# A change to a kernel

A Trainium2 kernel in raw Bass for eight cores. Each change is traced through the code before it is run; then its result is given, and at the end why.

## The inputs

From the reference program:

~~~python
D_MODEL = 2048
BATCH = 8
SEQ = 2048
DEPTH = 2
HEAD_DIM = 128
MIX_HEADS = D_MODEL // HEAD_DIM
MLA_HEADS = MIX_HEADS // 2
NSA_HEADS = MIX_HEADS // 4
MOBA_HEADS = MIX_HEADS - MLA_HEADS - NSA_HEADS
MIX_WIDTH = (MLA_HEADS + NSA_HEADS + MOBA_HEADS) * HEAD_DIM
ROPE_THETA = 500000.0
PARTIAL_ROT = HEAD_DIM // 4
QBLK = 128
MLA_Q_RANK = 512
MLA_KV_RANK = 512
MLA_NOPE = 128
MLA_ROPE = 64
MLA_V = HEAD_DIM
NSA_CMP_LEN = 32
NSA_CMP_STRIDE = 16
NSA_CMP_HIDDEN = HEAD_DIM
NSA_SEL_LEN = 64
NSA_SEL_TOPK = 16
NSA_WINDOW = 512
NSA_FORCE_SCORE = 1.0e4
MOBA_BLOCK = 256
MOBA_TOPK = 3
MOBA_QCHUNK = 64
MEM_LEN = 256
MEM_HEADS = 4
D_FF = 4 * D_MODEL
DEEPNORM_ALPHA = (2 * DEPTH) ** 0.25
DEEPNORM_BETA = (8 * DEPTH) ** -0.25
IN_WIDTH = sum(IN_SPLITS)
kernel_name = 'hybrid_mla_nsa_moba_deepnorm'
def setup_inputs(seed: int = 0) -> dict:
    key = jax.random.key(seed)
    ks = jax.random.split(key, 24)
    L, D = DEPTH, D_MODEL
    f32 = jnp.float32
    def w(k, shape, fan_in, scale=1.0):
        return jax.random.normal(k, shape, f32) * (scale * fan_in ** -0.5)
    def gain(k, shape):
        return 1.0 + 0.02 * jax.random.normal(k, shape, f32)
    def bias(k, shape):
        return 0.02 * jax.random.normal(k, shape, f32)
    return {
        'x': jax.random.normal(ks[0], (BATCH, SEQ, D), f32),
        'mem': jax.random.normal(ks[1], (BATCH, MEM_LEN, D), f32),
        'ln_in_g': gain(ks[2], (D,)),
        'ln_in_b': bias(ks[3], (D,)),
        'w_in': w(ks[4], (L, D, IN_WIDTH), D),
        'mla_q_norm': gain(ks[5], (L, MLA_Q_RANK)),
        'mla_kv_norm': gain(ks[6], (L, MLA_KV_RANK)),
        'mla_w_uq': w(ks[7], (L, MLA_Q_RANK, MLA_HEADS * (MLA_NOPE + MLA_ROPE)), MLA_Q_RANK),
        'mla_w_ukv': w(ks[8], (L, MLA_KV_RANK, MLA_HEADS * (MLA_NOPE + MLA_V)), MLA_KV_RANK),
        'nsa_cmp_w1': w(ks[9], (L, 2, NSA_CMP_LEN * HEAD_DIM, NSA_CMP_HIDDEN), NSA_CMP_LEN * HEAD_DIM),
        'nsa_cmp_w2': w(ks[10], (L, 2, NSA_CMP_HIDDEN, HEAD_DIM), NSA_CMP_HIDDEN),
        'nsa_cmp_pos': 0.1 * jax.random.normal(ks[11], (L, 2, NSA_CMP_LEN, HEAD_DIM), f32),
        'w_out': w(ks[12], (L, MIX_WIDTH, D), MIX_WIDTH, DEEPNORM_BETA),
        'ln1_g': gain(ks[13], (L, D)),
        'ln1_b': bias(ks[14], (L, D)),
        'mem_wq': w(ks[15], (L, D, D), D),
        'mem_wkv': w(ks[16], (L, D, 2 * D), D),
        'mem_wo': w(ks[17], (L, D, D), D, DEEPNORM_BETA),
        'ln2_g': gain(ks[18], (L, D)),
        'ln2_b': bias(ks[19], (L, D)),
        'mlp_w1': w(ks[20], (L, D, D_FF), D),
        'mlp_w2': w(ks[21], (L, D_FF, D), D_FF, DEEPNORM_BETA),
        'ln3_g': gain(ks[22], (L, D)),
        'ln3_b': bias(ks[23], (L, D)),
    }
~~~

## The kernel

This version passes the check below. Parts that the changes do not touch are left out, as marked.

~~~python
import ml_dtypes
import numpy as np
import concourse.bass as bass
import concourse.mybir as mybir
from concourse.bass_utils import run_bass_kernel_spmd
F32 = mybir.dt.float32
BF16 = mybir.dt.bfloat16
AF = mybir.ActivationFunctionType
ALU = mybir.AluOpType
AX = mybir.AxisListType
D = 2048
S_ = 2048
NT = 16
# ... lines 14 to 20 left out
class Tk:
    __slots__ = ("w", "r", "excl", "dead")
    def __init__(self, inherit=None):
        self.w = ()
        self.r = dict(inherit) if inherit else {}
        self.excl = False
        self.dead = None
# ... lines 28 to 30 left out
        self.tks = tks
        self.tk = tks[0]
    def __getitem__(self, k):
        return self.h[k]
class Sched:
    def __init__(self, nc):
# ... lines 37 to 44 left out
        self.dsem = {q: [[self._sem(), 0] for _ in range(n)] for q, n in (("sp", 16), ("pool", 16), ("act", 16))}
        self.drr = {q: 0 for q in self.dsem}
        self.total = 0
    def _sem(self):
        self.nsem += 1
        return self.nc.semaphore(f"sm{self.nsem}").__enter__()
# ... lines 51 to 102 left out
    def op(self, eng, fn, reads=(), writes=()):
        todo = self._waits(eng, self._gather(eng, reads, writes, False))
        for tok in todo[:-1]:
            self.e[eng].wait_ge(tok[0], tok[1])
        if todo and eng == "pool":
            self.e[eng].wait_ge(todo[-1][0], todo[-1][1])
        ins = fn(self.e[eng])
        if todo and eng != "pool":
            ins._wait_ge(todo[-1][0], todo[-1][1])
        if self.pcnt[eng] >= 30000:
            self.psem[eng] = self._sem()
            self.pcnt[eng] = 0
        self.pcnt[eng] += 1
        if eng == "pe":
            self.total += 1
        sem = self.psem[eng]
        ins.then_inc(sem, 1)
        tok = (sem, self.pcnt[eng], eng, self._snapshot(eng))
        for t in reads:
            t.r[eng] = tok
        for t in writes:
            t.w = (tok,)
            t.r = {}
        return tok
    def dma(self, q, out, in_, reads=(), writes=(), **kw):
        toks = self._gather(q, reads, writes, True)
        lst = self.dsem[q]
        i = self.drr[q]
        self.drr[q] = (i + 1) % len(lst)
        ent = lst[i]
        if ent[1] > 0:
            toks.append((ent[0], 16 * ent[1], "dma", None))
        for tok in self._waits(q, toks):
            self.e[q].wait_ge(tok[0], tok[1])
        ent[1] += 1
        self.e[q].dma_start(out=out, in_=in_, **kw).then_inc(ent[0], 16)
        tok = (ent[0], 16 * ent[1], "dma", self._snapshot(q))
        for t in reads:
            t.r[("d", ent[0].num)] = tok
        for t in writes:
            t.w = (tok,)
            t.r = {}
        return tok
# ... lines 146 to 162 left out
class Arena:
# ... lines 164 to 167 left out
    def alloc(self, name, shape, dt, at, nsub=1, adopt=None, view=None):
        nb = 4 if dt == F32 else 2
        for s in shape[1:]:
            nb *= s
        lo, hi = at, at + nb
        assert at % 32 == 0 and hi <= SB_SIZE, (name, at, hi)
        inh = {}
        keep = []
        for rec in self.recs:
            rlo, rhi, tks, rname = rec
            if rhi <= lo or rlo >= hi:
                keep.append(rec)
                continue
            for tk in tks:
                if tk.dead is None:
                    tk.dead = f"{rname} overwritten by {name}"
                _merge(inh, tk)
            if rlo < lo or rhi > hi:
                keep.append(rec)
        self.n += 1
        h = view
        if h is None:
            h = self.nc.alloc_sbuf_tensor_at(f"b{self.n}_{name}", list(shape), dt, offset=SB_BASE + at, align_bytes=32)
        tks = [Tk(inh) for _ in range(nsub)]
        if adopt is not None:
            for i, tk in enumerate(tks):
                w = {}
                for src in adopt(i):
                    for tok in src.w:
                        if tok[0].num not in w or w[tok[0].num][1] < tok[1]:
                            w[tok[0].num] = tok
                tk.w = tuple(w.values())
        keep.append((lo, hi, tks, name))
        self.recs = keep
        return Buf(h, tks)
class Rot:
    def __init__(self, bufs):
        self.bufs = bufs
        self.i = 0
    def next(self):
        b = self.bufs[self.i]
        self.i = (self.i + 1) % len(self.bufs)
        return b
# ... lines 211 to 244 left out
def make_consts():
# ... lines 246 to 291 left out
    nb = np.arange(8)
# ... lines 293 to 320 left out
W_SPECS = [("wi_" + n, [DEPTH, 128, 16, SLAB_N[n]]) for n, _ in IN_SLABS] + [
# ... lines 322 to 328 left out
def lay_out(inp):
# ... lines 330 to 356 left out
    for n in ("ln_in_g", "ln_in_b", "ln1_g", "ln1_b", "ln2_g", "ln2_b", "ln3_g", "ln3_b"):
        w[n] = c(inp[n])
    return w
A_H = 0
A_S1 = 65536
A_S2 = 81920
A_KR = 98304
A_NQ = 102400
A_KS = 118784
A_KW = 122880
A_VS = 126976
A_VW = 131104
A_NSM = 135232
A_MQ = 136704
A_MK = 153088
# ... lines 372 to 378 stand in the diff
    A = Arena(nc)
    def din(name, shape, dt=F32):
        return nc.dram_tensor(name, list(shape), dt, kind="ExternalInput").ap()
    def dscr(name, shape, dt):
        return nc.dram_tensor(name, list(shape), dt, kind="Internal").ap()
    x_d = din("x", [S_, D])
    mem_d = din("mem", [256, D])
    W = {n: din(n, s) for n, s in W_SPECS}
    C = {n: din(n, s, dt) for n, s, dt in CONST_SPECS}
    out_d = nc.dram_tensor("out", [S_, D], F32, kind="ExternalOutput").ap()
    hres = [dscr(f"hres{i}", [S_, D], F32) for i in range(3)]
    hres_tk = [[Tk() for _ in range(NT)] for _ in range(3)]
    memt_d = dscr("memt", [128, 2, 16, 128], BF16)
    memt_tk = Tk()
# ... lines 393 to 402 left out
    PS = nc.psum_tensor("ps", [128, 4096], F32).__enter__()
    PB = PS[:, :].bitcast(BF16)
    bank = [Tk() for _ in range(8)]
# ... lines 406 to 408 left out
    def nb(n):
        p = (bpos[0] + n - 1) // n * n % 6
        bpos[0] = (p + n) % 6
        return p
    def bk(i, a=0, b=512):
        return PS[:, i * 512 + a:i * 512 + b]
    def bkb(i, a=0, b=1024):
        return PB[:, i * 1024 + a:i * 1024 + b]
    ca = [A_C]
    def cbuf(name, shape, dt):
        nbytes = (4 if dt == F32 else 2)
        for s in shape[1:]:
            nbytes *= s
        b = A.alloc(name, shape, dt, ca[0])
        ca[0] += (nbytes + 31) // 32 * 32
        return b
    ident = cbuf("ident", [128, 128], BF16)
    tri = cbuf("tri", [128, 128], BF16)
    anti = cbuf("anti", [128, 128], BF16)
    p64 = cbuf("p64", [128, 128], BF16)
    p32 = cbuf("p32", [32, 32], BF16)
    small = cbuf("small", [128, 96], F32)
    small_tk = [Tk() for _ in range(96)]
    small_i = [0]
    accs = Rot([cbuf(f"acc{i}", [128, 128], F32) for i in range(3)])
    ones = cbuf("ones", [128, 128], BF16)
    epsc = cbuf("epsc", [128, 1], F32)
    qg = cbuf("qg", [128, 4], F32)
    kvg = cbuf("kvg", [128, 4], F32)
    cm0 = cbuf("cm0", [128, 256], BF16)
    S.op("dve", lambda e: e.memset(ones[:, :], 1.0), writes=[ones.tk])
# ... lines 440 to 445 stand in the diff
            i = 0
        small_i[0] = i + n
        return small[:, i:i + n], small_tk[i:i + n]
    def mm(out, lhsT, rhs, start, stop, reads, writes):
        tok = S.op("pe", lambda e: e.matmul(out, lhsT, rhs, start=start, stop=stop, skip_group_check=True),
                   reads=reads, writes=writes)
        if casts and S.total >= casts[0][0]:
            k = Tk()
            k.w = (tok,)
            casts.pop(0)[1](k)
# ... lines 456 to 459 left out
    def w2_cast(l, i, after=()):
# ... lines 461 to 465 left out
    def tp(out, in_, reads, writes):
        return S.op("pe", lambda e: e.transpose(out, in_, ident[:, :]), reads=list(reads) + [ident.tk], writes=writes)
    def act(out, in_, func, reads, writes, **kw):
        return S.op("act", lambda e: e.activation(out, in_, func, **kw), reads=reads, writes=writes)
    def cp(eng, out, in_, reads, writes):
        if eng == "act":
            return act(out, in_, AF.Copy, reads, writes)
        return S.op(eng, lambda e: e.tensor_copy(out, in_), reads=reads, writes=writes)
    def tt(out, a, b, op, reads, writes, eng="dve"):
# ... lines 475 to 478 left out
    def stt(out, a, s, b, op0, op1, reads, writes, **kw):
        return S.op("dve", lambda e: e.scalar_tensor_tensor(out=out, in0=a, scalar=s, in1=b, op0=op0, op1=op1, **kw),
                    reads=reads, writes=writes)
# ... lines 482 to 489 left out
    class Slots:
# ... lines 491 to 494 left out
        def at(self, when, fn):
            self.n += 1
            self.q.append((when, self.n, fn))
            self.q.sort(key=lambda e: e[:2])
# ... lines 499 to 502 left out
        def flush(self):
            while self.q:
                self.q.pop(0)[2]()
        def until(self, cond):
            while not cond():
                self.q.pop(0)[2]()
    slots = Slots()
    class LN:
        def __init__(self, g_ap, b_ap, g_at, b_at, hb_ats, dst, dst_tk, hT, evac, space, trbank, spread=False):
            self.g = A.alloc("ln_g", [128, D], F32, g_at)
            self.b = A.alloc("ln_b", [128, D], F32, b_at)
            if spread:
                for v, ap in ((self.g, g_ap), (self.b, b_ap)):
                    S.op("pool", lambda e: e.memset(v[:, :], 0.0), writes=[v.tk])
                    S.dma("sp", v[0:128:32, :], ap.partition_broadcast(4), writes=[v.tk])
            else:
                S.dma("sp", self.g[:, :], g_ap.partition_broadcast(128), writes=[self.g.tk])
# ... lines 520 to 525 stand in the diff
            tok = S.op("dve", lambda e: e.memset(self.acc[:, :], 0.0), reads=[], writes=[self.acc.tk])
# ... lines 527 to 535 stand in the diff
        def square(self, t, y, hf):
            sq, sqk = self.part(t, 4 + hf)
            act(self.junk[:, :], y[:, hf * 1024:(hf + 1) * 1024], AF.Square, [y.tk, sqk], [self.junk.tk, sqk], accum_out=sq)
        def norm(self, t, y, st):
            a0 = t * 8
            s12, sk = sm(2)
            S.op("dve", lambda e: e.tensor_reduce(out=s12, in_=self.acc[:, a0:a0 + 8].rearrange("p (a b) -> p a b", a=2),
                                                  axis=AX.X, op=ALU.add), reads=self.acck[a0:a0 + 8], writes=sk)
            ts(s12, s12, 1.0 / D, None, ALU.mult, None, sk, sk)
            mean = s12[:, 0:1]
            q, qk = sm()
            stt(q, mean, mean, epsc[:, 0:1], ALU.mult, ALU.subtract, sk + [epsc.tk], qk)
            sd, sdk = sm()
            act(sd, q, AF.Sqrt, qk + sk, sdk, scale=-1.0, bias=s12[:, 1:2])
            st["sd"] = (sd, sdk)
            stt(y[:, :], y[:, :], mean, self.g[:, :], ALU.subtract, ALU.mult, [y.tk, self.g.tk] + sk, [y.tk])
        def norm2(self, t, y, st):
            sd, sdk = st["sd"]
            rstd, rk = sm()
            S.op("dve", lambda e: e.reciprocal(rstd, sd), reads=sdk, writes=rk)
            stt(y[:, :], y[:, :], rstd, self.b[:, :], ALU.mult, ALU.add, [y.tk, self.b.tk] + rk, [y.tk])
            dk = [self.dst_tk[t]] if self.dst_tk is not None else []
            S.dma("sp", self.dst[t * 128:(t + 1) * 128, :], y[:, :], reads=[y.tk], writes=dk)
            if self.hT is None:
                st["free"] = True
        def cast(self, t, y, st):
# ... lines 562 to 567 stand in the diff
                tp(bkb(p + j // 8, (j % 8) * 128, (j % 8 + 1) * 128), st["hb"][:, j * 128:(j + 1) * 128],
                   [st["hb"].tk], [bank[p + j // 8]])
            for g2 in range(2):
                if callable(self.hT):
                    o, otk = self.hT(t, g2)
                else:
                    o, otk = self.hT[:, g2 * 8:(g2 + 1) * 8, t * 128:(t + 1) * 128], self.hT.tks[t]
                cp(self.evac, o, bkb(p + g2).rearrange("p (j q) -> p j q", j=8), [bank[p + g2]], [otk])
            st["done"] = True
        def go(self, t, y, after=None):
            st = {"free": False, "done": False}
            w = max(slots.now + 1500, self.next)
            self.next = w + self.space
            slots.at(w, lambda: self.norm(t, y, st))
            slots.at(w + 3000, lambda: self.norm2(t, y, st))
            if self.hT is not None:
# ... lines 584 to 590 stand in the diff
    trot = Rot([4, 6])
    def load_in(l, n, at, after=()):
        b = A.alloc("wi" + n, [128, 16, SLAB_N[n]], BF16, at)
        S.dma("pool", b[:, :, :], W["wi_" + n][l], reads=list(after), writes=[b.tk])
        return b
    def rope(raw, raw_tk, out, out_tk, pb, pb_tk, R, tab, pm, prb, t1, t2):
        mm(PS[0:R, prb * 512:prb * 512 + 512], pm[0:R, 0:R], raw, True, True, [pm.tk, raw_tk], [bank[prb]])
        tt(t1[0:R, :], pb, tab[0:R, 0, :], ALU.mult, [pb_tk, tab.tk], [t1.tk])
        tt(t2[0:R, :], PS[0:R, prb * 512:prb * 512 + 512], tab[0:R, 1, :], ALU.mult, [bank[prb], tab.tk], [t2.tk])
        tt(out, t1[0:R, :], t2[0:R, :], ALU.add, [t1.tk, t2.tk], [out_tk])
    def in_proj(l, hT, wA, wB, ln_in=None):
        T_ = {}
# ... lines 603 to 673 left out
        def compress():
# ... lines 675 to 692 left out
            def part(i):
                src = srcs[i]
                a = mrot.next()
                for ll in range(32):
                    rhs = src[:, ll, 0:127] if ll < 16 else src[:, ll - 16, 1:128]
                    mm(bk(a, 0, 127), cw[i][:, ll, :], rhs, ll == 0, ll == 31, [cw[i].tk, src.tk], [bank[a]])
                b = mrot.next()
                for ll in range(32):
                    mm(bk(b, 0, 1), cw[i][:, ll, :], pos[i][:, ll:ll + 1], ll == 0, ll == 31, [cw[i].tk, pos[i].tk], [bank[b]])
                cc, cck = sm()
                cp("dve", cc, bk(b, 0, 1), [bank[b]], cck)
                X, U = xg[:, 0:127], ug[:, 0:127]
                ts(X, bk(a, 0, 127), cc, None, ALU.add, None, [bank[a]] + cck, [xg.tk])
                tt(U, X, X, ALU.mult, [xg.tk], [ug.tk])
                ts(U, U, 0.0713548162726, 1.5957691216057308, ALU.mult, ALU.add, [ug.tk], [ug.tk])
                tt(U, U, X, ALU.mult, [ug.tk, xg.tk], [ug.tk])
                act(U, U, AF.Sigmoid, [ug.tk], [ug.tk])
                tt(hid[:, 0:127], U, X, ALU.mult, [ug.tk, xg.tk], [hid.tk])
                def fin():
                    o = mrot.next()
                    if i == 0:
                        mm(bk(o, 0, 127), cw2[0][:, :], hid[:, 0:127], True, True, [cw2[0].tk, hid.tk], [bank[o]])
                        cp("dve", kcT[:, 0:127], bk(o, 0, 127), [bank[o]], [kcT.tk])
                    else:
                        mm(PS[0:127, o * 512:o * 512 + 128], hid[:, 0:127], cw2[1][:, :], True, True,
                           [cw2[1].tk, hid.tk], [bank[o]])
                        cp("dve", vca[0:127, 0:128], PS[0:127, o * 512:o * 512 + 128], [bank[o]], [vca.tk])
                return fin
# ... lines 721 to 737 left out
        wG = load_in(l, "G", A_S1)
        tabs = Rot([A.alloc("rtab", [128, 2, 512], F32, A_S0 + 4096 * i) for i in range(2)])
# ... lines 740 to 744 left out
        wH = load_in(l, "H", A_S2)
        mk = A.alloc("mk", [128, 4, S_], BF16, A_MK, nsub=16)
        mks = lambda h: (lambda cs: mk[:, h, cs])
        feat(wG, [(h * 128, mks(h), (lambda c, h=h: mk.tks[h * 4 + c]), True) for h in range(4)], 32, "rope32", p32, tabs)
        flush_pend()
        wI = load_in(l, "I", A_S0)
# ... lines 751 to 759 stand in the diff
            ts(kmf[:, :], kmf[:, :], 1.0 / 256, None, ALU.mult, None, [kmf.tk], [kmf.tk])
            cp("dve", kmh[:, :], kmf[:, :], [kmf.tk], [kmh.tk])
            tt(kmf[:, :], kmf[:, :], kmh[:, :], ALU.subtract, [kmf.tk, kmh.tk], [kmf.tk])
            cp("dve", kml[:, :], kmf[:, :], [kmf.tk], [kml.tk])
        def rms_job(w, g, dst):
            acc = accs.next()
            acck = [Tk() for _ in range(16)]
            tok = S.op("dve", lambda e: e.memset(acc[:, :], 0.0), writes=[acc.tk])
# ... lines 768 to 771 left out
            for t in range(NT):
                b = mrot.next()
                mm16(b, 512, lambda kt: hT[:, kt, t * 128:(t + 1) * 128], lambda kt: w[:, kt, :], [hT.tks[t], w.tk])
# ... lines 775 to 777 left out
                sd, sdk = sm()
                act(sd, ss, AF.Sqrt, [acck[t]], sdk)
                r, rk = sm()
# ... lines 781 to 807 left out
        T_.update(mv=mv, vsw=vsw, gate=gate, ks=ks, kw=kw, nq=nq, kr=kr, kcT=kcT, vca=vca, mq=mq, mk=mk, cq=cq,
                  ckv=ckv, kmh=kmh, kml=kml)
# ... lines 810 to 812 left out
        st = []
# ... lines 814 to 865 left out
    def dense_block(j, ents, k_ap, k_tk, q_ap, q_tk, v_ap, v_tk, scale, final, extra=None, paired=None):
        out = []
        st_ = {"o": None, "first": True}
# ... lines 869 to 874 left out
        for si, e in enumerate(ents):
# ... lines 876 to 879 left out
            def Sf(d, entries=entries):
# ... lines 881 to 891 left out
                xs = [a for a in add if a[3] == d]
# ... lines 893 to 930 left out
    def plain_final(kt, j, ons, evac):
        def final(o, later):
            rv, rk = sm(2)
# ... lines 934 to 952 left out
    def up_gen(T_, w, H, tabs, tmp_at, evac):
# ... lines 954 to 958 left out
        for c in range(4):
# ... lines 960 to 988 left out
            for t in range(4 * c, 4 * c + 4, 2):
                first = True
                b = frot.next()
                for u in range(2):
                    for kt in range(4):
                        mm(bk(b, u * 256, u * 256 + 256), ckv[:, kt, (t + u) * 128:(t + u + 1) * 128], w[:, kt, 640:896],
                           first, kt == 3, krd, [bank[b]])
                        first = False
# ... lines 997 to 1002 left out
    class Fold:
# ... lines 1004 to 1006 left out
        def place(self, mem_at, kv_at, ring_ats, st_ats, evac, fbank):
            self.memT = A.alloc("memT", [128, 2, 16, 128], BF16, mem_at)
            S.dma("sp", self.memT[:, :, :, :], memt_d, reads=[memt_tk], writes=[self.memT.tk])
            self.kv = A.alloc("fkv", [128, 4, 256], BF16, kv_at)
            self.ring = list(ring_ats)
            self.sts = Rot([A.alloc("fst", [128, 1024], BF16, a) for a in st_ats])
            self.evac, self.fbank = evac, fbank
            self.slabs = {}
            self.nl = self.u
        def load(self, last):
            l, u = self.l, self.nl
            if u > last:
                return
            self.nl += 1
            side, h, i = u // 32, u % 32 // 8, u % 8
            at = self.ring[u % len(self.ring)]
            if i < 4:
                b = A.alloc("fw", [128, 16, 128], BF16, at)
                S.dma("pool", b[:, :, :], W["wkv"][l, 16 * side + h * 4 + i], writes=[b.tk])
            else:
                b = A.alloc("fw", [128, 4, 512], BF16, at)
                S.dma("pool", b[:, :, :], W["wo" if side else "wqt"][l, h * 4 + i - 4], writes=[b.tk])
            self.slabs[u] = b
        def gen(self, n):
# ... lines 1031 to 1033 left out
            for _ in range(n):
# ... lines 1035 to 1049 left out
                for hf in range(2):
                    b = self.fbank()
                    if side == 0:
                        first = True
                        for z in range(2):
                            for kt in range(4):
                                mm(bk(b, z * 256, z * 256 + 256), w[:, kt, (hf * 2 + z) * 128:(hf * 2 + z + 1) * 128],
                                   kv[:, kt, :], first, kt == 3, [w.tk, kv.tk], [bank[b]])
                                first = False
# ... lines 1059 to 1075 left out
    def attention(l, T_):
# ... lines 1077 to 1088 left out
        kmh, kml = T_["kmh"], T_["kml"]
# ... lines 1090 to 1098 left out
        def sel_gate():
            first = True
            for T in range(8, 16):
                for h in range(4):
                    col = ((T - 8) * 4 + h) * 8
                    for km in (kmh, kml):
                        mm(bk(MB, col, col + 8), mq[:, h, T * 128:(T + 1) * 128], km[:, h * 8:(h + 1) * 8], first, True,
                           [mq.tks[h * 4 + T // 4], km.tk], [bank[MB]])
                        first = False
# ... lines 1108 to 1192 left out
        fold = Fold(l)
# ... lines 1194 to 1199 left out
        def nsa_final(h, j, gi, acc, ab):
            def final(o, later):
                rv, rk = sm(2)
# ... lines 1203 to 1219 left out
        def cmp_step(j, h0, acc, imp, cm):
# ... lines 1221 to 1229 left out
            def PV(P, later):
# ... lines 1231 to 1235 left out
                rv, rk = sm(4)
# ... lines 1237 to 1301 left out
        after = []
        for j in range(8):
            acc, ab = accs_[j % 2]
# ... lines 1305 to 1346 left out
        wo_slabs = [None] * 4
# ... lines 1348 to 1351 left out
        for p in range(4):
# ... lines 1353 to 1356 left out
            for z in range(2):
# ... lines 1358 to 1360 left out
                def rp(j, lo_=lo_, hi_=hi_):
                    def f(entries, d):
                        r = []
                        for kt, col, q0, n in entries:
                            b_ = col // 512
                            src = lo_ if b_ == 0 else hi_
# ... lines 1367 to 1380 left out
            if p < 3:
# ... lines 1382 to 1384 left out
                fill.add(up_gen(T_, wu, nxt, utabs, u_at, "dve"))
                tot += 112 * 216.0
                if p == 0:
                    fold.place(PBs, PBs + 8192, [PBs + 10240 + 4096 * i for i in range(3)], [PBs + 22528, A_SC + 20544],
                               "dve", frot.next)
                    fill.add(fold.gen(32 - fold.u))
                    tot += (32 - fold.u) * 8 * 216.0
            if p == 0:
                steps[16].prep = lambda: early.update(w=up_load(l, 2, w_at))
            if p == 3:
                load_wout(0, A_S1)
# ... lines 1396 to 1408 stand in the diff
    LG, LB = 102400, 110592
    def load_res(y, src, t):
        S.dma("sp", y[:, :], hres[src][t * 128:(t + 1) * 128, :], reads=[hres_tk[src][t]], writes=[y.tk])
    class Ring:
        def __init__(self, bufs):
            self.bufs = bufs
            self.st = [None] * len(bufs)
            self.i = 0
        def next(self):
            i = self.i
            self.i = (i + 1) % len(self.bufs)
            st = self.st[i]
# ... lines 1421 to 1438 stand in the diff
                stt(y[:, c * 512:(c + 1) * 512], y[:, c * 512:(c + 1) * 512], float(ALPHA), bk(b), ALU.mult, ALU.add,
                    [y.tk, bank[b], ak], [y.tk, ak], accum_out=a)
                if c % 2 == 1:
                    ln.square(t, y, c // 2)
                if c == 3:
                    ring.st[yi] = ln.go(t, y)
                slots.tick(216.0 * K)
# ... lines 1446 to 1469 stand in the diff
        S.dma("sp", fah[1][:, :, :], fa_d[1], reads=[fa_tk[1]], writes=[fah[1].tk])
        fb = [None] * 8
        for m in range(4):
            fb[m] = A.alloc(f"fb{m}", [128, D], BF16, A_S2 + 4096 * m)
        fb[4] = A.alloc("fb4", [128, D], BF16, A_KR)
        fb[5] = A.alloc("fb5", [128, D], BF16, 126976)
        fb[6] = A.alloc("fb6", [128, D], BF16, 131072)
        for m in range(7):
            S.dma("sp", fb[m][:, :], fb_d[m], reads=[fb_tk[m]], writes=[fb[m].tk])
        PT = A.alloc("PT", [128, 8, S_], BF16, A_MQ, nsub=32)
# ... lines 1480 to 1482 left out
        for c in range(4):
            cs = slice(c * 512, (c + 1) * 512)
            for h in range(4):
# ... lines 1486 to 1506 left out
                slots.tick(6912)
        while pend:
            pend.pop(0)()
        slots.flush()
        phase(f"xo{l}")
        fb[7] = A.alloc("fb7", [128, D], BF16, A_S1)
        S.dma("sp", fb[7][:, :], fb_d[7], reads=[fb_tk[7]], writes=[fb[7].tk])
        HB = [[[A.alloc("HB", [128, 8, 512], BF16, A_H + 8192 * (4 * k + 2 * i + j), nsub=4) for j in range(2)]
               for i in range(2)] for k in range(2)]
        def hout(t, g2):
            b = HB[t // 8][g2][t % 8 // 4]
            return b[:, :, (t % 4) * 128:(t % 4 + 1) * 128], b.tks[t % 4]
        ln = LN(W["ln2_g"][l], W["ln2_b"][l], LG, LB, HBA, hres[dst], hres_tk[dst], hout, "act", 8200, lambda: 6)
        slabs = {n: w1_load(l, n) for n in range(2)}
# ... lines 1521 to 1527 stand in the diff
    def w1_load(l, n):
        b = A.alloc("w1s", [128, 16, 256], BF16, SLAB_AT[n % 4], nsub=2)
        S.dma("pool", b[:, :, :], W["w1"][l, n], writes=b.tks)
        return b
    def sub(out, a, b, op, reads, writes, parts=2):
# ... lines 1533 to 1535 left out
    def mlp_up(l, HB, slabs, ring, tail):
        st0 = [ring.st[i] for i in (3, 0, 1, 2)]
# ... lines 1538 to 1540 left out
        rrs = Rot([A.alloc("rr", [128, 2, 512], BF16, 65536 + 2048 * i) for i in range(2)])
# ... lines 1542 to 1545 left out
        def poll():
            while waiting and waiting[0][0]():
                waiting.pop(0)[1]()
# ... lines 1549 to 1579 left out
        def group(units, work, after=None):
# ... lines 1581 to 1589 left out
            def lhs(p, n, k):
# ... lines 1591 to 1608 left out
            def prod(p, pair, first):
                for u, (n, blk) in enumerate(units):
                    b = 2 * pair + u
                    r = rhs(p, blk)
                    for k in range(8):
                        a, ak = lhs(p, n, k)
# ... lines 1615 to 1707 left out
    def mlp(l, HB, slabs, ring, src, dst, dst_tk, last):
# ... lines 1709 to 1786 left out
        acc = accs.next()
# ... lines 1788 to 1791 left out
        junk = A.alloc("mjunk", [128, 512], BF16, 100352)
        GB = W["ln3_g"][l], W["ln3_b"][l]
        def stats(t0, n, buf, bk_):
            a0 = t0 * 8
            s12 = buf[:, 0:2 * n].rearrange("p (t a) -> p t a", a=2)
            S.op("dve", lambda e: e.tensor_reduce(out=s12, in_=acc[:, a0:a0 + 8 * n].rearrange("p (t a b) -> p t a b", a=2, b=4),
                                                  axis=AX.X, op=ALU.add), reads=acck[a0:a0 + 8 * n], writes=bk_)
            ts(buf[:, 0:2 * n], buf[:, 0:2 * n], 1.0 / D, None, ALU.mult, None, bk_, bk_)
            q, sd, r, nbias = (buf[:, (2 + i) * n:(3 + i) * n] for i in range(4))
            tt(q, s12[:, :, 0], s12[:, :, 0], ALU.mult, bk_, bk_)
            tt(q, s12[:, :, 1], q, ALU.subtract, bk_, bk_)
            act(sd, q, AF.Sqrt, bk_ + [eps2c.tk], bk_, bias=eps2c[:, 0:1])
            S.op("dve", lambda e: e.reciprocal(r, sd), reads=bk_, writes=bk_)
            stt(nbias, s12[:, :, 0], -1.0, r, ALU.mult, ALU.mult, bk_, bk_)
            return s12[:, :, 0], r, nbias
        def row_done(T, tok):
# ... lines 1808 to 1814 stand in the diff
            gq = A.alloc("ngq", [128, 512], F32, 98304)
            bq = A.alloc("nbq", [128, 512], F32, 202496 + 4096)
            pcs = Rot(pcs.bufs[:2])
            todo = [(c, t) for c in range(4) for t in range(8)]
            held = {}
# ... lines 1820 to 1825 left out
            for i, (c, t) in enumerate(todo):
                if t == 0:
                    S.dma("pool", gq[:, :], GB[0][c * 512:(c + 1) * 512].partition_broadcast(128), writes=[gq.tk])
                    S.dma("pool", bq[:, :], GB[1][c * 512:(c + 1) * 512].partition_broadcast(128), writes=[bq.tk])
# ... lines 1830 to 1833 left out
                p = held.pop(i)
                act(p[:, :], p[:, :], AF.Identity, [p.tk, sb.tk], [p.tk], scale=r[:, t:t + 1], bias=nbias[:, t:t + 1])
                tt(p[:, :], p[:, :], gq[:, :], ALU.mult, [p.tk, gq.tk], [p.tk])
                tt(p[:, :], p[:, :], bq[:, :], ALU.add, [p.tk, bq.tk], [p.tk])
                w = [dst_tk[t]] if dst_tk is not None and c == 0 else []
                tok = S.dma("pool", dst[t * 128:(t + 1) * 128, c * 512:(c + 1) * 512], p[:, :], reads=[p.tk], writes=w)
                if c > 0:
                    row_done(t, tok)
                yield
# ... lines 1843 to 1849 stand in the diff
                box["m"], box["r"], _ = stats(T, 1, buf, [buf.tk])
            def h1(h):
                y = yap(t, 2 * h, 2)
                stt(y, y, box["m"][:, 0:1], gl["g"][:, h * 1024:h * 1024 + 1024], ALU.subtract, ALU.mult,
                    tks[2 * h:2 * h + 2] + [gl["g"].tk, buf.tk], tks[2 * h:2 * h + 2])
            def h2(h):
                y = yap(t, 2 * h, 2)
                stt(y, y, box["r"][:, 0:1], gl["b"][:, h * 1024:h * 1024 + 1024], ALU.mult, ALU.add,
                    tks[2 * h:2 * h + 2] + [gl["b"].tk, buf.tk], tks[2 * h:2 * h + 2])
                w = [dst_tk[T]] if dst_tk is not None and h == 0 else []
                tok = S.dma("sp", dst[T * 128:(T + 1) * 128, h * 1024:h * 1024 + 1024], y, reads=tks[2 * h:2 * h + 2], writes=w)
# ... lines 1861 to 1869 left out
        for ui, u in enumerate(units):
# ... lines 1871 to 1883 left out
            first, final = c == 0, c == 3
# ... lines 1885 to 1892 left out
            def evac(base, ts_, cq, tps, head, fin):
                if fin or len(tps) == 1:
                    for tp_ in tps:
                        t, b = ts_ + tp_, base + tp_
                        y, yk = yap(t, cq), ytk(t, cq)
                        if fin:
# ... lines 1899 to 1901 left out
                            act(junk[:, :], y, AF.Square, [yk, acck[i + 4]], [junk.tk, acck[i + 4]],
                                accum_out=acc[:, i + 4:i + 5])
# ... lines 1904 to 2050 left out
        hT = A.alloc("hT", [128, 16, S_], BF16, A_H, nsub=16)
# ... lines 2052 to 2059 left out
        def tr(t):
# ... lines 2061 to 2069 left out
        def opening(t, half):
# ... lines 2071 to 2077 left out
            elif half == 0:
                tr(t + 2)
# ... lines 2080 to 2082 left out
        return nxt["wA"], nxt["wB"], opening, hT
    def wB_ready(nxt, l):
        nxt["wB"] = load_in(l + 1, "B", A_S2)
    hT = A.alloc("hT", [128, 16, S_], BF16, A_H, nsub=16)
    XA = [A_MQ, A_MQ + 8192, A_S0, A_S0 + 8192, A_KS]
    xr = Rot([A.alloc("x", [128, D], F32, a) for a in XA])
    xs = {}
    def ldx(t):
        if t < NT + 2:
            xs[t] = xr.next()
            src = x_d[t * 128:(t + 1) * 128, :] if t < NT else mem_d[(t - NT) * 128:(t - NT + 1) * 128, :]
# ... lines 2094 to 2108 stand in the diff
    for t in range(3, 5):
        ldx(t)
    sts = {}
# ... lines 2112 to 2133 stand in the diff
            S.op("dve", lambda e: e.tensor_reduce(out=s12, in_=ln0.acc[:, a0:a0 + 8].rearrange("p (a b) -> p a b", a=2),
                                                  axis=AX.X, op=ALU.add), reads=ln0.acck[a0:a0 + 8], writes=sk)
            ts(m, s12[:, 0:1], 1.0 / D, None, ALU.mult, None, sk, [mk_])
            q, qk = sm()
            tt(q, m, m, ALU.mult, [mk_], qk)
            stt(q, s12[:, 1:2], 1.0 / D, q, ALU.mult, ALU.subtract, sk + qk, qk)
# ... lines 2140 to 2152 stand in the diff
            tp(bkb(p + j // 8, (j % 8) * 128, (j % 8 + 1) * 128), st["hb"][:, j * 128:(j + 1) * 128], [st["hb"].tk], [bank[p + j // 8]])
        mts = A.alloc("mts", [128, 16, 128], BF16, A_NQ + 4096 * mt)
        for g2 in range(2):
            cp("act", mts[:, g2 * 8:(g2 + 1) * 8, :], bkb(p + g2).rearrange("p (j q) -> p j q", j=8), [bank[p + g2]], [mts.tk])
        S.dma("sp", memt_d[:, mt, :, :], mts[:, :, :], reads=[mts.tk], writes=[memt_tk])
    def ln_norm(v):
        if v < NT + 2:
# ... lines 2160 to 2169 stand in the diff
        elif v < NT + 2:
            mem_trans(v - NT, sts[v])
    def ln_in(t, half):
        def each(*todo):
# ... lines 2174 to 2190 stand in the diff
    for l in range(DEPTH):
# ... lines 2192 to 2200 stand in the diff
        nxt = mlp(l, HB, slabs, ring, 2, out_d if last else hres[0], None if last else hres_tk[0], last)
        if not last:
            wA, wB, opening, hT = nxt
    slots.flush()
    S.finish()
# ... lines 2206 to 2223 left out
~~~

## The check

Each version is built for the chip and then run in the instruction-level simulator with its race detector on. The run must end, and the outputs must be finite and agree with the reference within bounds. A version can fail by a data race, a semaphore race, a deadlock, NaN or inf, wrong values, a read of memory that it has not written, or a refusal by the build. The simulator fills memory that was never written with NaN and refuses most reads of bytes that still belong to an earlier tile.

## Change 1, to the kernel above

~~~diff
--- before.py
+++ after.py
@@ -372,7 +372,7 @@
 A_MV = 169472
 A_S0 = 185984
 A_TAIL = 202368
-A_C = 208896
+A_C = 208800
 def build_program():
     nc = bass.Bass("TRN2", target_bir_lowering=False)
     S = Sched(nc)
@@ -440,6 +440,8 @@
     S.op("dve", lambda e: e.memset(epsc[:, :], 1e-5), writes=[epsc.tk])
     eps2c = cbuf("eps2c", [128, 1], F32)
     S.op("dve", lambda e: e.memset(eps2c[:, :], 1e-5 / ALPHA ** 2), writes=[eps2c.tk])
+    rn = cbuf("rn", [128, 32], F32)
+    rn_tk = [Tk() for _ in range(32)]
     def sm(n=1):
         i = small_i[0]
         if i + n > 96:
@@ -520,6 +522,7 @@
                 S.dma("sp", self.b[:, :], b_ap.partition_broadcast(128), writes=[self.b.tk])
             self.hb = Rot([A.alloc("ln_hb", [128, D], BF16, a) for a in hb_ats])
             self.dst, self.dst_tk, self.hT, self.evac, self.space, self.trbank = dst, dst_tk, hT, evac, space, trbank
+            self.halves = False
             self.junk = A.alloc("ln_junk", [128, 1024], BF16, A_TAIL + 4224)
             self.acc = accs.next()
             self.acck = [Tk() for _ in range(128)]
@@ -527,9 +530,8 @@
             for k in self.acck:
                 k.w = (tok,)
             self.next = 0.0
-            if spread:
-                for v in (self.g, self.b):
-                    S.op("dve", lambda e: e.stream_shuffle(v[:, :], v[:, :], [0] * 32), reads=[v.tk], writes=[v.tk])
+        def spread(self, v):
+            S.op("dve", lambda e: e.stream_shuffle(v[:, :], v[:, :], [0] * 32), reads=[v.tk], writes=[v.tk])
         def part(self, t, c):
             i = t * 8 + c
             return self.acc[:, i:i + 1], self.acck[i]
@@ -562,6 +564,13 @@
             st["hb"] = self.hb.next()
             act(st["hb"][:, :], y[:, :], AF.Copy, [y.tk], [st["hb"].tk])
             st["free"] = True
+        def trans1(self, t, st, g2):
+            p = self.trbank()
+            for j in range(8):
+                tp(bkb(p, j * 128, (j + 1) * 128), st["hb"][:, (g2 * 8 + j) * 128:(g2 * 8 + j + 1) * 128], [st["hb"].tk], [bank[p]])
+            cp(self.evac, self.hT[:, g2 * 8:(g2 + 1) * 8, t * 128:(t + 1) * 128], bkb(p).rearrange("p (j q) -> p j q", j=8),
+               [bank[p]], [self.hT.tks[t]])
+            st["done"] = g2 == 1
         def trans(self, t, st):
             p = self.trbank()
             for j in range(16):
@@ -584,7 +593,11 @@
                 slots.at(w + 8000, lambda: self.cast(t, y, st))
                 if after is not None:
                     slots.at(w + 8000, after)
-                slots.at(w + 12500, lambda: self.trans(t, st))
+                if self.halves:
+                    for g2 in range(2):
+                        slots.at(w + 11000 + 3450 * g2, lambda g2=g2: self.trans1(t, st, g2))
+                else:
+                    slots.at(w + 12500, lambda: self.trans(t, st))
             elif after is not None:
                 slots.at(w + 3000, after)
             return st
@@ -751,9 +764,9 @@
         cq = A.alloc("cq", [128, 4, S_], BF16, A_S1, nsub=16)
         junk = A.alloc("junk", [128, 512], BF16, A_TAIL)
         cns = Rot([A.alloc("cn", [128, 512], BF16, A_TAIL + 1024 + 1024 * i) for i in range(3)])
-        kmf = A.alloc("kmf", [128, 32], F32, A_TAIL + 6208)
-        kmh = A.alloc("kmh", [128, 32], BF16, A_TAIL + 6336)
-        kml = A.alloc("kml", [128, 32], BF16, A_TAIL + 6400)
+        kmf = A.alloc("kmf", [128, 32], F32, A_TAIL + 6048)
+        kmh = A.alloc("kmh", [128, 32], BF16, A_TAIL + 6208)
+        kml = A.alloc("kml", [128, 32], BF16, A_TAIL + 6272)
         def kmean():
             S.op("dve", lambda e: e.tensor_reduce(out=kmf[:, :], in_=mk[:, :, :].rearrange("p h (n k) -> p (h n) k", k=256),
                                                   axis=AX.X, op=ALU.add), reads=mk.tks, writes=[kmf.tk])
@@ -1396,13 +1409,14 @@
                 load_wout(1, A_S2)
                 load_wout(2, PBs)
                 load_wout(3, PBs + 16384)
+                y0 = None if l else first_row()
             run_attn(steps, Ps, lambda i, n: tot / (n - 6) if i >= 2 else 0.0)
             fill.drain()
             cur = nxt
         orot.bufs[:] = [4, 5, 6]
         frot.bufs[:] = [7]
         orot.i = frot.i = 0
-        return wo_slabs, fold
+        return wo_slabs, fold, y0
     R0 = 186112
     YA = [R0, R0 + 8192, 118784]
     HBA = [202496]
@@ -1421,18 +1435,19 @@
             if st is not None:
                 slots.until(lambda: st["free"])
             return i, self.bufs[i]
-    def sweep(ln, ring, src, K, lhs, lhs_tk, rhs, rhs_tk, between=None):
-        pre = {}
+    def sweep(ln, ring, load, K, lhs, lhs_tk, rhs, rhs_tk, between=None, banks=None, pre=None):
+        pre = pre or {}
+        banks = banks or (lambda: nb(1))
         def ld(t):
-            if t < NT:
+            if t < NT and t not in pre:
                 pre[t] = ring.next()
-                load_res(pre[t][1], src, t)
+                load(pre[t][1], t)
         ld(0)
         ld(1)
         for t in range(NT):
-            yi, y = pre.pop(t)
+            yi, y = pre[t]
             for c in range(4):
-                b = nb(1)
+                b = banks()
                 for k in range(K):
                     mm(bk(b), lhs(k, t), rhs(k, c), k == 0, k == K - 1, [lhs_tk(k, t), rhs_tk(k, c)], [bank[b]])
                 a, ak = ln.part(t, c)
@@ -1446,24 +1461,60 @@
                 if c == 2:
                     ld(t + 2)
                 if between is not None:
-                    between(t, c)
-    def out_proj(l, wos, fold, src, dst):
+                    between(t, c, pre)
+    def load_x(y, t):
+        S.dma("sp", y[:, :], x_d[t * 128:(t + 1) * 128, :], writes=[y.tk])
+    def spread_in(name, ap, at):
+        v = A.alloc(name, [128, D], F32, at)
+        S.dma("sp", v[0:128:32, :], ap.partition_broadcast(4), writes=[v.tk])
+        S.op("dve", lambda e: e.stream_shuffle(v[:, :], v[:, :], [0] * 32), reads=[v.tk], writes=[v.tk])
+        return v
+    def row_scale(y, t, g, g_tk):
+        stt(y[:, :], y[:, :], rn[:, 2 * t + 1:2 * t + 2], g, ALU.subtract, ALU.mult, [y.tk, rn_tk[2 * t + 1]] + g_tk, [y.tk])
+    def row_shift(y, t, b):
+        stt(y[:, :], y[:, :], rn[:, 2 * t:2 * t + 1], b[:, :], ALU.mult, ALU.add, [y.tk, rn_tk[2 * t], b.tk], [y.tk])
+    def first_row():
+        y = A.alloc("y", [128, D], F32, R0)
+        load_x(y, 0)
+        row_scale(y, 0, *(lambda g: (g[:, :], [g.tk]))(spread_in("lni_g", W["ln_in_g"], R0 + 8192)))
+        row_shift(y, 0, spread_in("lni_b", W["ln_in_b"], R0 + 8192))
+        return y
+    def out_proj(l, wos, fold, y0, src, dst):
         hc = A.alloc("hT", [128, 16, S_], BF16, A_H, nsub=16, view=hT.h, adopt=lambda t: [catt[k].tks[t // 2] for k in range(16)])
-        ring = Ring([A.alloc("y", [128, D], F32, a) for a in YA])
+        if l == 0:
+            gs = spread_in("lni_g", W["ln_in_g"], 118784)
+            gi = PS[:, 1024:3072]
+            gk = bank[2:6]
+            for i in range(4):
+                act(bk(2 + i), gs[:, i * 512:(i + 1) * 512], AF.Copy, [gs.tk], [bank[2 + i]])
+            bi = spread_in("lni_b", W["ln_in_b"], 177920)
+            ring = Ring([y0] + [A.alloc("y", [128, D], F32, a) for a in YA[1:]])
+            pre = {0: ring.next()}
+        else:
+            ring = Ring([A.alloc("y", [128, D], F32, a) for a in YA])
+            pre = {}
         ln = LN(W["ln1_g"][l], W["ln1_b"][l], LG, LB, HBA, hres[dst], hres_tk[dst], hc, "act", 8000, lambda: 6)
+        ln.halves = l == 0
         fah = [None, None]
-        fold.place(169728, 133120, [A_KR, 126976, 177920, 182016], [131072], "act", lambda: nb(1))
+        fold.place(169728, 133120, [A_KR, 126976] + ([177920, 182016] if l else []), [131072], "act", (lambda: nb(1)) if l else lambda: 7)
         fill.add(fold.gen(32))
         per = 32 * 1728.0 / 46
-        def between(t, c):
+        def between(t, c, pre):
             if t > 0:
                 fill.run(per)
             if t == 13 and c == 0:
                 fill.drain()
+            if l == 0 and t + 1 < NT:
+                if c == 2:
+                    row_scale(pre[t + 1][1], t + 1, gi, gk)
+                if c == 3:
+                    row_shift(pre[t + 1][1], t + 1, bi)
+            if (t, c) == ((13, 0) if l else (14, 3)):
                 fah[0] = A.alloc("fa0", [128, 16, 512], BF16, 169728)
                 S.dma("sp", fah[0][:, :, :], fa_d[0], reads=[fa_tk[0]], writes=[fah[0].tk])
-        sweep(ln, ring, src, 16, lambda k, t: hc[:, k, t * 128:(t + 1) * 128], lambda k, t: hc.tks[t],
-              lambda k, c: wos[c][:, k, :], lambda k, c: wos[c].tk, between)
+        mains = Rot([0, 1])
+        sweep(ln, ring, (lambda y, t: load_res(y, src, t)) if l else load_x, 16, lambda k, t: hc[:, k, t * 128:(t + 1) * 128],
+              lambda k, t: hc.tks[t], lambda k, c: wos[c][:, k, :], lambda k, c: wos[c].tk, between, None if l else mains.next, pre)
         return hc, fah, ring
     def cross(l, hT, fah, ring, src, dst):
         fah[1] = A.alloc("fa1", [128, 16, 512], BF16, A_S1)
@@ -1521,7 +1572,7 @@
         ring.bufs.append(A.alloc("y", [128, D], F32, A_S1 + 4096))
         ring.st.append(None)
         ring.i = 3
-        sweep(ln, ring, src, 8, lambda k, t: PT[:, k, t * 128:(t + 1) * 128], lambda k, t: PT.tks[(t // 4) * 8 + k],
+        sweep(ln, ring, lambda y, t: load_res(y, src, t), 8, lambda k, t: PT[:, k, t * 128:(t + 1) * 128], lambda k, t: PT.tks[(t // 4) * 8 + k],
               lambda k, c: fb[k][:, c * 512:(c + 1) * 512], lambda k, c: fb[k].tk)
         return HB, slabs, ring
     SLAB_AT = [169728, 177920, 69632, 186112]
@@ -1808,7 +1859,7 @@
             if dst_tk is not None:
                 dst_tk[T].w = tuple(dst_tk[T].w) + (tok,)
         def norm0():
-            sb = A.alloc("nst", [128, 48], F32, 208640)
+            sb = A.alloc("nst", [128, 48], F32, 101376)
             _, r, nbias = stats(0, 8, sb, [sb.tk])
             yield
             pcs = Rot([A.alloc("npc", [128, 512], F32, 202496 + 2048 * i) for i in range(3)])
@@ -1843,7 +1894,7 @@
         gl = {}
         def norm1(t):
             T = 8 + t
-            buf = A.alloc("ns1", [128, 6], F32, 208640 + 32 * t)
+            buf = A.alloc("ns1", [128, 6], F32, 101632 + 32 * t)
             box = {}
             tks = yb[t // 2].tks[(t % 2) * 4:(t % 2) * 4 + 4]
             def a():
@@ -2094,15 +2145,13 @@
             S.dma("sp", xs[t][:, :], src, writes=[xs[t].tk])
     S.dma("sp", ident[:, :], C["ident"], writes=[ident.tk])
     ldx(0)
-    ln0 = LN(W["ln_in_g"], W["ln_in_b"], A_NQ, A_NQ + 8192, [A_KR, A_TAIL], hres[0], hres_tk[0], hT, "act", 0, trot.next, spread=True)
+    ln0 = LN(W["ln_in_g"], W["ln_in_b"], A_NQ, A_NQ + 8192, [A_KR, A_TAIL], None, None, hT, "act", 0, trot.next, spread=True)
     ldx(1)
     x0 = Tk()
     x0.w = xs[0].tk.w
     wB = load_in(0, "B", A_S2, [x0])
     ldx(2)
-    x2 = Tk()
-    x2.w = xs[2].tk.w
-    wA = load_in(0, "A", A_S1, [x2])
+    wA = load_in(0, "A", A_S1)
     for n, b in (("tri", tri), ("anti", anti), ("p64", p64), ("p32", p32)):
         S.dma("sp", b[:, :], C[n], writes=[b.tk])
     S.dma("sp", cm0[:, :], C["cmpmask"][0], writes=[cm0.tk])
@@ -2112,22 +2161,22 @@
     mv0 = {}
     def ln_stats(t):
         y = xs[t]
-        if t % 2 == 0:
+        if t % 3 != 1:
+            for hf in range(2):
+                a, ak = ln0.part(t, hf)
+                act(ln0.junk[:, :], y[:, hf * 1024:(hf + 1) * 1024], AF.Copy, [y.tk, ak], [ln0.junk.tk, ak], accum_out=a)
+                ln0.square(t, y, hf)
+        else:
             st, sk = sm(24)
             for c in range(4):
                 S.op("dve", lambda e: e.bn_stats(st[:, 6 * c:6 * c + 6], y[:, c * 512:(c + 1) * 512]), reads=[y.tk],
                      writes=sk[6 * c:6 * c + 6])
             mv0[t] = st, sk
-        else:
-            for hf in range(2):
-                a, ak = ln0.part(t, hf)
-                act(ln0.junk[:, :], y[:, hf * 1024:(hf + 1) * 1024], AF.Copy, [y.tk, ak], [ln0.junk.tk, ak], accum_out=a)
-                ln0.square(t, y, hf)
     def ln_coef(t):
         y = xs[t]
-        r, rk = sm()
+        r, rk = rn[:, 2 * t:2 * t + 1], rn_tk[2 * t]
+        m, mk_ = rn[:, 2 * t + 1:2 * t + 2], rn_tk[2 * t + 1]
         sd, sdk = sm()
-        m, mk_ = ln0.part(t, 0)
         if t not in mv0:
             a0 = t * 8
             s12, sk = sm(2)
@@ -2140,13 +2189,23 @@
             act(sd, q, AF.Sqrt, qk + [epsc.tk], sdk, bias=epsc[:, 0:1])
         else:
             st, sk = mv0.pop(t)
-            v, vk = ln0.part(t, 1)
-            S.op("dve", lambda e: e.bn_aggr(ln0.acc[:, t * 8:t * 8 + 2], st), reads=sk, writes=[mk_, vk])
-            act(sd, v, AF.Sqrt, [vk, epsc.tk], sdk, bias=epsc[:, 0:1])
+            ag, agk = sm(2)
+            S.op("dve", lambda e: e.bn_aggr(ag, st), reads=sk, writes=agk)
+            act(sd, ag[:, 1:2], AF.Sqrt, agk + [epsc.tk], sdk, bias=epsc[:, 0:1])
+            cp("dve", m, ag[:, 0:1], agk, [mk_])
         stt(y[:, :], y[:, :], m, ln0.g[:, :], ALU.subtract, ALU.mult, [y.tk, ln0.g.tk, mk_], [y.tk])
-        S.op("dve", lambda e: e.reciprocal(r, sd), reads=sdk, writes=rk)
-        stt(y[:, :], y[:, :], r, ln0.b[:, :], ALU.mult, ALU.add, [y.tk, ln0.b.tk] + rk, [y.tk])
-        S.dma("sp", hres[0][t * 128:(t + 1) * 128, :], y[:, :], reads=[y.tk], writes=[hres_tk[0][t]])
+        S.op("dve", lambda e: e.reciprocal(r, sd), reads=sdk, writes=[rk])
+    def ln_rows(v):
+        if v < NT + 2:
+            st = sts[v]
+            st["hb"] = ln0.hb.next()
+            y = xs.pop(v)
+            if v < NT:
+                r, rk = rn[:, 2 * v:2 * v + 1], rn_tk[2 * v]
+                stt(st["hb"][:, :], y[:, :], r, ln0.b[:, :], ALU.mult, ALU.add, [y.tk, ln0.b.tk, rk], [st["hb"].tk])
+            else:
+                act(st["hb"][:, :], y[:, :], AF.Copy, [y.tk], [st["hb"].tk])
+            ldx(v + 5)
     def mem_trans(mt, st):
         p = trot.next()
         for j in range(16):
@@ -2160,10 +2219,6 @@
             sts[v] = {}
             if v < NT:
                 ln_coef(v)
-    def ln_cast(v):
-        if v < NT + 2:
-            ln0.cast(v, xs.pop(v), sts[v])
-            ldx(v + 5)
     def ln_tr(v):
         if v < NT:
             ln0.trans(v, sts[v])
@@ -2174,17 +2229,17 @@
             for f, v in todo:
                 f(v)
         i = None if t is None else 2 * t + half
-        st_, no_, ca_, tr_ = ln_stats, ln_norm, ln_cast, ln_tr
-        first = {None: ((st_, 0), (st_, 1), (no_, 0), (ca_, 0), (tr_, 0), (no_, 1), (ca_, 1), (st_, 2), (tr_, 1)),
-                 0: ((st_, 3), (no_, 2), (ca_, 2)), 1: ((tr_, 2), (st_, 4), (no_, 3)), 2: ((ca_, 3), (tr_, 3), (st_, 5), (no_, 4)),
-                 3: ((ca_, 4), (st_, 6), (no_, 5)), 4: ((tr_, 4),), 5: ((ca_, 5), (st_, 7), (no_, 6))}
+        st, no, ro, tr = ln_stats, ln_norm, ln_rows, ln_tr
+        first = {None: ((st, 0), (ln0.spread, ln0.g), (ln0.spread, ln0.b), (no, 0), (ro, 0), (tr, 0), (st, 1), (no, 1), (ro, 1), (st, 2)),
+                 0: ((tr, 1), (no, 2), (ro, 2), (st, 3)), 1: ((tr, 2), (no, 3), (st, 4)), 2: ((ro, 3), (no, 4)),
+                 3: ((tr, 3), (st, 5)), 4: ((ro, 4), (no, 5), (st, 6)), 5: ((tr, 4), (ro, 5), (no, 6), (st, 7))}
         if i in first:
             each(*first[i])
         elif half == 0:
             ln_tr(t + 2)
         else:
+            ln_rows(t + 3)
             ln_norm(t + 4)
-            ln_cast(t + 3)
             if t + 5 < NT:
                 ln_stats(t + 5)
     opening = ln_in
@@ -2192,9 +2247,9 @@
         last = l == DEPTH - 1
         phase(f"in{l}")
         T_ = in_proj(l, hT, wA, wB, opening)
-        wos, fold = attention(l, T_)
+        wos, fold, y0 = attention(l, T_)
         phase(f"out{l}")
-        hT, fah, ring = out_proj(l, wos, fold, 0, 1)
+        hT, fah, ring = out_proj(l, wos, fold, y0, 0, 1)
         phase(f"sc{l}")
         HB, slabs, ring = cross(l, hT, fah, ring, 1, 2)
         phase(f"mlp{l}")
~~~

### Trace

1. Hunks, in order.
- `A_C` 208896 to 208800; new constant buffer `rn` [128,32] F32 with 32 trackers.
- `LN.halves` flag; the shuffle moves out into `LN.spread`; new `trans1` (one PSUM bank per half); `go` schedules it at w+11000 and w+14450.
- `kmf`, `kmh`, `kml` move to A_TAIL+6048, +6208, +6272.
- `attention` calls `first_row()` at p == 3 and returns `y0`.
- `sweep` takes `load`, `banks`, `pre`.
- New `load_x`, `spread_in`, `row_scale`, `row_shift`, `first_row`.
- `out_proj` at l == 0 recomputes the input norm from `x_d`: gain in PSUM banks 2 to 5, bias at 177920, main banks 0 and 1, fold bank 7, fold ring of two, `fa0` loaded at (14,3).
- `cross` passes a lambda; `nst` moves to 101376, `ns1` to 101632.
- `ln0` has no destination; `wA` drops its wait on x2; `ln_stats` picks by `t % 3`; `ln_coef` writes `rn`; `ln_rows` replaces `ln_cast`; new opening table; `y0` is passed on.

2. Constant space. The printed buffers take ident, tri, anti, p64 4×256, p32 64, small 384, accs 1536, ones 256, epsc 32, qg 32, kvg 32, cm0 512, eps2c 32, in total 3904 bytes. The old end is 208896+3904 = 212800; the new end is 208800+3904+128 = 212832, which is 32 bytes higher. `SB_SIZE` is left out. Below A_C: `kml` ends at 202368+6272+64 = 208704, `ln_junk` at 202368+4224+2048 = 208640, `npc` at 208640. All stop under 208800, and 208416, 208576, 208640 are multiples of 32. The old `ns1` range reached 208888, which explains the move.

3. MLP moves. `mjunk` spans 100352 to 101376, `ngq` 98304 to 100352, `nst` 101376 to 101568, `ns1` 101632 up to 101856+24 = 101880, below LG = 102400. The ranges are disjoint among the printed lines; the other MLP allocations are left out.

4. `rn` writers. For t = 0 to 15, `ln_coef` writes column 2t+1 (mean) by `ts(m, ...)` or `cp("dve", m, ag[:, 0:1], ...)` and column 2t by the reciprocal. The opening table calls `no` for 0 to 6, then `ln_norm(t + 4)` from i = 7 (t = 3) for 7 onward. `ro` covers 0 to 5, then `ln_rows(t + 3)` from 6. Stats cover 0 to 7, then t+5. Each `ro v` follows `no v`, each `tr v` follows `ro v`. With two `hb` buffers, `ro 2` reuses the buffer of row 0 after `tr 0`, `ro 5` follows `tr 3`, and `ln_rows(6)` follows `tr 4`. `ldx(v + 5)` reuses the slot of row v after its last read is issued. Both `spread` calls precede `no 0`. In the act branch columns 2, 3, 6, 7 of `acc` hold the zero memset, so the reduce gives sum and sum of squares. The arithmetic (x−m)·g·r+b matches in `row_scale` and `row_shift`.

5. `spread_in`, the new read. The function runs three lines:
`v = A.alloc(name, [128, D], F32, at)`,
`S.dma("sp", v[0:128:32, :], ap.partition_broadcast(4), writes=[v.tk])`,
`stream_shuffle(v[:, :], v[:, :], [0] * 32)`.
The DMA writes partitions 0, 32, 64 and 96 only. The shuffle names `v[:, :]` as input, all 128 partitions by 2048 columns. Who writes the other 124 partitions under the name `lni_g` before that read? `A.alloc` with `view=None` makes a fresh tensor by `alloc_sbuf_tensor_at(f"b{self.n}_{name}", ...)` and writes nothing. The same pattern in `LN.__init__` has a line ahead of the DMA, `S.op("pool", lambda e: e.memset(v[:, :], 0.0), writes=[v.tk])`, which covers all partitions. `spread_in` has no such line.

6. What those bytes hold. The first call is in `first_row`, at R0+8192 = 194304, up to 202496. Earlier `x` at A_S0+8192 = 194176 covered 194176 to 202368, and `wI` at A_S0 and attention buffers came later. So partitions 1 to 31, 33 to 63 and so on still hold bytes of earlier tensors when the shuffle reads them. The mask of zeros selects only the first partition of each group, so the values produced would be right; the Trainium skill does not say whether the shuffle fetches unselected partitions. The operand as written spans them, and the simulator refuses most reads of bytes that belong to an earlier tile. The tracker `v.tk` orders the shuffle after the DMA and after the old readers, which settles races but supplies no writer. The other three calls (194304 again, 118784, 177920) repeat the fault. This one is reached on every schedule, at the end of layer 0 attention.

7. Reuse at 194304. `lni_b` is allocated after `row_scale` has read `lni_g`; `alloc` merges the old tracker into `inh`, so the DMA inherits the read. Likewise `y` at 118784 is allocated after the four copies from `gs`, and inherits them.

8. PSUM in `out_proj`, l = 0. `gi = PS[:, 1024:3072]` is banks 2 to 5, written by four F32 ScalarE copies. `mains` yields 0, 1; `fold` uses 7; `trans1` uses bank 6 only, `bkb(6, 0..1024)`, 1024 bf16 = 2048 bytes. The old `trans` would have used 6 and 7, which `halves` avoids. `row_scale` has one PSUM tensor input, inside the limit of one that the Trainium skill states on its page PSUM — Partial Sum Buffer, and it lists `gk` as reads. No matmul in the printed lines targets banks 2 to 5 before the last `row_scale` at t = 14. A 2048-column read across four banks is allowed by the Trainium skill's Advanced Engine Details and Errata, which notes multi-bank reads in one instruction.

9. Ring. `pre = {0: ring.next()}` holds slot 0 with `y0`; `ld(0)` skips it, `ld(1)` takes slot 1, and at t = 0, c = 2 `ld(2)` takes slot 2. `row_scale(pre[1])` at (0,2) and `row_shift` at (0,3) precede row 1's use. At t = 14 row 15 is normed, loaded at (13,2). `bi` spans 177920 to 186112; `fa0` spans 169728 to 186112 and is allocated at (14,3) after the last `row_shift`, in that order inside `between`. `hb` reuse: trans1 of row t ends at w+14450, the next cast is at w+16000 or later.

10. `hres[0]`. At l = 0 it is no longer written, and `out_proj` loads from `x_d`; at l = 1 the MLP of layer 0 has written it. Removing the x2 wait on `wA` drops pacing only, since A_S1 has no earlier user there.

11. Weighing. The shuffle in `spread_in` over 124 partitions never written under that name is certain on every schedule. The 32 extra bytes against the unseen `SB_SIZE` could stop the build first, but nothing printed shows it. The forecast is a refused read of bytes that still belong to another tile, first in `first_row`.

Verdict before the run: it reads memory that it has not written, or goes out of bounds (chance of passing: 14 in 100).

### Result

The version read memory that it had not written, or went out of bounds.

~~~text
RuntimeError: Attempt to read data for sbuf tensor b235_lni_g_11592 (id: 224) accessed memory that's potentially conflicting with
  - b111_vh_3942 (line 190, 
~~~

## Why change 1 failed

Another version passed the same check. Against the failing version:

~~~diff
--- before.py
+++ after.py
@@ -1466,6 +1466,7 @@
         S.dma("sp", y[:, :], x_d[t * 128:(t + 1) * 128, :], writes=[y.tk])
     def spread_in(name, ap, at):
         v = A.alloc(name, [128, D], F32, at)
+        S.op("pool", lambda e: e.memset(v[:, :], 0.0), writes=[v.tk])
         S.dma("sp", v[0:128:32, :], ap.partition_broadcast(4), writes=[v.tk])
         S.op("dve", lambda e: e.stream_shuffle(v[:, :], v[:, :], [0] * 32), reads=[v.tk], writes=[v.tk])
         return v
~~~

The message names a read of `b235_lni_g` whose bytes still belong to `b111_vh`. `spread_in` allocates a fresh [128, 2048] tensor, and its DMA writes only `v[0:128:32, :]`, partitions 0, 32, 64 and 96. `stream_shuffle(v[:, :], v[:, :], [0] * 32)` then names all 128 partitions as input, so 124 of them have no writer under the new name. The deciding rule is the check's own, shown by the message: most reads of bytes that still belong to an earlier tile are refused, this one among them. The message prints no instruction and no address; the reader is likely the shuffle in `first_row`, at R0+8192 = 194304, the first of two allocations named `lni_g`.

The passing kernel has the same DMA and shuffle in `LN.__init__`, protected by `memset(v[:, :], 0.0)` before the DMA. The repair adds that memset to `spread_in`, so every partition has a writer and `v.tk` orders memset, DMA, shuffle. If a mask of zeros copies each group's first partition, as the kernel intends, the zeros never reach a result and the line only satisfies the checker; harm on a chip is unsettled (not run).

The trace in hindsight. Step 5 decided it, by finding no writer for 124 partitions and comparing with the memset in `LN.__init__`. Step 6 named `x`, `wI` and unnamed attention buffers as earlier holders; the message gives `vh`, whose allocation is left out. Its claim that the shuffled values would be right rests on the mask's meaning, which the repaired version bears out in the simulator: it holds zeros in those 124 partitions and still agrees with the reference; the chip was not run. Step 2 rested on the unseen `SB_SIZE`; the build succeeded, so the end at 212832 fits. Steps 3 and 8 leaned on left-out lines; the passing version differs only by the memset, so the `nst` and `ns1` moves, the bank plan and the ring pass the check unchanged.

To carry over. When a change copies a partial-partition DMA followed by an instruction over the whole tile into a new helper, check that the line which first wrote all partitions under the new tensor's name was copied too.
